# A change to a kernel

A Trainium2 kernel in Tile for eight cores. Each change is traced through the code before it is run; then its result is given, and at the end why.

## The inputs

From the reference program:

~~~python
D_MODEL = 2048
BATCH = 1
SEQ = 256
DEPTH = 1
CHUNK = 64
EPS = 1e-6
GLA_HEADS = 4
GLA_DK = 128
GLA_DV = 256
GLA_GATE_RANK = 16
GLA_GATE_TAU = 16.0
GDN_HEADS = 8
GDN_DK = 128
GDN_DV = 128
GDN_CONV = 4
MIX_WIDTH = GLA_HEADS * GLA_DV + GDN_HEADS * GDN_DV
GLA_QK = GLA_HEADS * GLA_DK
GLA_V = GLA_HEADS * GLA_DV
GDN_QK = GDN_HEADS * GDN_DK
GDN_V = GDN_HEADS * GDN_DV
SPLIT_SIZES = (GLA_QK, GLA_QK, GLA_V, GLA_GATE_RANK, GLA_V,
               GDN_QK, GDN_QK, GDN_V, GDN_HEADS, GDN_HEADS, GDN_V)
IN_COLS = sum(SPLIT_SIZES)
D_FF = ((8 * D_MODEL // 3 + 255) // 256) * 256
kernel_name = "hybrid_gla_gated_deltanet_block"
_drawn_inputs = setup_float32
def setup_float32(seed: int = 0) -> dict:
    key = jax.random.key(0)
    ks = jax.random.split(key, 20)
    f32 = jnp.float32
    def nrm(k, shape, scale):
        return jax.random.normal(k, shape, f32) * scale
    def gain(k, n):
        return 1.0 + 0.02 * jax.random.normal(k, (n,), f32)
    dt = jnp.exp(jax.random.uniform(ks[9], (GDN_HEADS,), f32, np.log(1e-3), np.log(1e-1)))
    dt_bias = dt + jnp.log(-jnp.expm1(-dt))
    return {
        "x": jax.random.normal(ks[0], (BATCH, SEQ, D_MODEL), f32),
        "attn_norm_w": gain(ks[1], D_MODEL),
        "w_in": nrm(ks[2], (D_MODEL, IN_COLS), D_MODEL ** -0.5),
        "gla_gate_w2": nrm(ks[3], (GLA_GATE_RANK, GLA_QK), GLA_GATE_RANK ** -0.5),
        "gla_gate_b": nrm(ks[4], (GLA_QK,), 0.01),
        "gla_norm_w": gain(ks[5], GLA_DV),
        "gdn_conv_w": nrm(ks[6], (GDN_CONV, 2 * GDN_QK + GDN_V), GDN_CONV ** -0.5),
        "gdn_a_log": jnp.log(jax.random.uniform(ks[7], (GDN_HEADS,), f32, 1.0, 16.0)),
        "gdn_dt_bias": dt_bias,
        "gdn_norm_w": gain(ks[8], GDN_DV),
        "w_out": nrm(ks[10], (MIX_WIDTH, D_MODEL), MIX_WIDTH ** -0.5),
        "ffn_norm_w": gain(ks[11], D_MODEL),
        "w_gate": nrm(ks[12], (D_MODEL, D_FF), D_MODEL ** -0.5),
        "w_up": nrm(ks[13], (D_MODEL, D_FF), D_MODEL ** -0.5),
        "w_down": nrm(ks[14], (D_FF, D_MODEL), D_FF ** -0.5),
        "final_norm_w": gain(ks[15], D_MODEL),
    }
def setup_float32(seed=0):
    import zlib
    import numpy as np
    out = dict(_drawn_inputs(seed))
    spreads = {}
    factors = {'gla_gate_b': 8.0,
     'gla_norm_w': 6.693,
     'gdn_norm_w': 7.032,
     'ffn_norm_w': 4.437,
     'final_norm_w': 2.746}
    for name, (base, spread) in spreads.items():
        noise = np.random.default_rng([zlib.crc32(name.encode()), seed]).standard_normal(out[name].shape)
        drawn = base * np.exp(spread * noise) if base else spread * noise
        out[name] = __import__('jax').numpy.asarray(drawn.astype(out[name].dtype))
    for name, factor in factors.items():
        out[name] = (out[name] * factor).astype(out[name].dtype)
    return out
def setup_inputs():
    return {k: jnp.asarray(v).astype(jnp.bfloat16) for k, v in setup_float32(0).items()}
~~~

## The kernel

This version passes the check below. Parts that the changes do not touch are left out, as marked.

~~~python
import numpy as np
import ml_dtypes
import concourse.bass as bass
import concourse.tile as tile
from concourse import mybir
from concourse.replica_groups import get_hbm_peer
BF = mybir.dt.bfloat16
F32 = mybir.dt.float32
ACT = mybir.ActivationFunctionType
OP = mybir.AluOpType
AX = mybir.AxisListType
ALL = ("core_a", "core_b", "hbm")
HALF = ("hbm", "core_a", "core_b")
EPS = 1e-6
NEG = -1.0e9
def input_shard_spec():
    return {
        "gdn_a_log": (ALL,),
        "gdn_dt_bias": (ALL,),
        "x": (None, None, "hbm"),
        "attn_norm_w": ("hbm",),
        "w_in": ("hbm", None),
# ... lines 23 to 32 left out
    def same(n):
        return (r // n) == (c // n)
# ... lines 35 to 50 left out
NCONST = 12
def blk(r):
    return (r % 2) * 4 + r // 2
def kernel(tc, ins, outs):
# ... lines 55 to 59 left out
    with tc.sbuf_pool(name="sb", bufs=1) as sb, tc.psum_pool(name="ps", bufs=8) as psp, tc.sbuf_pool(name="wk", bufs=2) as wk:
        def P(shape, dt=F32, name="ps"):
            return psp.tile(shape, dt, name=name, tag="ps")
        nid = [0]
        def S(shape, dt=BF, name=None, tag=None):
            nid[0] += 1
            return sb.tile(shape, dt, name=name or f"s{nid[0]}", tag=tag or f"t{nid[0]}")
# ... lines 67 to 93 left out
        for j, nm in enumerate(("bk", "bq", "bv", "av")):
# ... lines 95 to 100 left out
        def big(out, in_, lim=3):
            d = nc.sync.dma_start(out=out, in_=in_)
            bigs.append(d)
            if len(bigs) > lim + 1 and lim:
                tc.add_manual_dep(d.ins, bigs[-lim - 1].ins.name, mybir.DependencyInfo(mybir.DependencyClass.Sync, mybir.DependencyReason.DATA), reason="in flight")
            return d
        def loadw(nm, off, n, parts=1):
            wt[nm] = slot[nm]
            q = 8 // parts
            for j in range(parts):
                big(wt[nm][:, j * q:(j + 1) * q, :], win[:, j * q:(j + 1) * q, bass.ds(off, n)])
# ... lines 112 to 141 left out
        tx = {nm: S([128, 256], BF, "tx_" + nm, "tx_" + {"bz": "bk", "ag": "bq"}.get(nm, nm)) for nm in pk_}
        rx = {nm: S([128, 256], BF, "rx_" + nm) for nm in pk_}
# ... lines 144 to 146 left out
        with tc.collective(replica_groups=groups, shared_outs=[t[:] for b in bufs for t in b], sems=24) as cc:
            used = [0]
            def fl(t):
                a = t if isinstance(t, bass.AP) else t[:]
                n = len(a.shape)
                return a if n == 2 or (n == 3 and a.shape[1] == 8) else a.rearrange("p a b -> p (a b)" if n == 3 else "p r a b -> p r (a b)")
            def send(dst, src):
                sem = cc.sems[used[0]]
                used[0] += 1
                n = cc.remote_dma_broadcast_einops(fl(dst), fl(src), remote_sem=sem, repeat="R p f -> S p R f")
                cc.wait_inc(sem, n, acquire=[fl(dst)])
            def p2p(nm):
                sem = cc.sems[used[0]]
                used[0] += 1
                for arm in tc.SwitchCoreId([mybir.EngineType.Pool], n=128):
                    p = get_hbm_peer(arm.pa)
                    cc.remote_dma(rx[nm][:], tx[nm][:], remote_sem=sem, pid=p.peer_pid, routing_id=p.peer_routing_id, dma_engine_mask=p.peer_dma_mask)
                cc.wait_inc(sem, 16, acquire=[rx[nm][:]])
            body(tc, nc, S, P, wk, locals())
def body(tc, nc, S, P, wk, L):
    stc, stn = L["stc"], L["stn"]
    cst, xt, stg, albt, wt, wab, w2, xo, fwb, ins, big = (L[k] for k in "cst xt stg albt wt wab w2 xo fwb ins big".split())
    mx_s, mx_r, h_s, h_r, q_s, q_r, ff_s, ff_r, y_s, y_r, send, out = (L[k] for k in "mx_s mx_r h_s h_r q_s q_r ff_s ff_r y_s y_r send out".split())
    V, A, G, T = nc.vector, nc.scalar, nc.gpsimd, nc.tensor
    tx, rx, p2p = L["tx"], L["rx"], L["p2p"]
    idn = cst[:, IDN, :]
    def mm(o, l, r, st=True, sp=True):
        T.matmul(o, l, r, start=st, stop=sp)
    def act(o, i, f, **k):
        A.activation(out=o, in_=i, func=f, **k)
    def stt(o, a, s, b, o0, o1, **k):
        V.scalar_tensor_tensor(out=o, in0=a, scalar=s, in1=b, op0=o0, op1=o1, **k)
    def vv(o, a, b, op):
        V.tensor_tensor(o, a, b, op)
    def cp(e, o, i):
        if e:
            V.tensor_copy(out=o, in_=i)
        else:
            A.copy(out=o, in_=i)
    def colconst(v, name):
        t = S([128, 1], F32, name)
        V.memset(t[:], v)
        return t
    one1 = S([128, 128], BF, "one1")
    V.memset(one1[:], 1.0)
    def warm(p, n):
        for _ in range(n):
            mm(p, one1[:], one1[:, 0:p.shape[-1]])
# ... lines 195 to 199 left out
    c_one = colconst(1.0, "c_one")
    c_40 = colconst(40.0, "c_40")
# ... lines 202 to 211 left out
    R2 = range(2)
# ... lines 213 to 242 left out
    abp = P([128, 2, 32])
    warm(abp[:, :, :].rearrange("p a b -> p (a b)")[:, 0:64], 10)
    for i in R2:
        for k in range(8):
            mm(abp[:, i], hT[:, k, i * 128:(i + 1) * 128], wab[:, k, :], k == 0, k == 7)
# ... lines 248 to 252 left out
    nea = S([128, 1], F32, "nea")
    def diags(s):
        for j in range(4 * s, 4 * s + 4):
            V.tensor_scalar(diag[:, j, :], idn, pc[:, 16 + j:17 + j], None, OP.mult)
    def params():
        pst = P([128, 5], BF, "pst")
        T.transpose(pst[:], stn[:], idn[0:5, 0:5])
        V.tensor_copy(out=pc[:, 28:33], in_=pst[:])
    def part_items(w, sl, sink, sp=True, w_=0):
        box = {}
        def nth(k):
            def f():
                if k == 0:
                    box["p"] = P([128, 256])
                    warm(box["p"][:, 0:128], w_)
                mm(box["p"][:], w[:, k, sl], hT[:, k, :], k == 0, sp and k == 7)
                if k == 7:
                    sink(box["p"])
            return f
        return [nth(k) for k in range(8)]
    def give(nm, w_=0):
        def f(p):
            A.copy(out=tx[nm][:], in_=p[:])
            p2p(nm)
        return part_items(wt[nm], oth, f, True, w_)
    def keep(nm, post):
        box = {}
        def got():
            mm(box["p"][:], idn, rx[nm][:], False, True)
            post(box["p"])
        return part_items(wt[nm], own, lambda p: box.update(p=p), False) + [got]
    def both(nm):
        def f(p):
            vv(tx[nm][:], p[:], rsb[:], OP.mult)
            p2p(nm)
        return part_items(wt[nm], slice(0, 128), f)
    def run(items):
        for f in items:
            f()
    def pre_post(nm, dst):
        def f(p):
            t = S([128, 260], BF, "pre_" + nm)
            V.memset(t[:, 0:3], 0.0)
            vv(t[:, 3:259], p[:], rsb[:], OP.mult)
            dst[nm] = t
        return f
    def sigm(e, z):
        act(e, z, ACT.Relu, bias=c_40[:])
        act(e, e, ACT.Exp, scale=-1.0, bias=c_40[:])
        act(e, e, ACT.Ln, bias=c_one[:])
        act(e, e, ACT.Exp, scale=-1.0)
    def conv_T(pre, s):
        p = P([128, 256])
        for j in range(4):
            mm(p[:], diag[:, 4 * s + j, :], pre[:, j:j + 256], j == 0, j == 3)
        return p
    pre = {}
    run(give("bk"))
    pstc = P([128, 12], BF, "pstc")
    T.transpose(pstc[:], stc[:], idn[0:12, 0:12])
    V.tensor_copy(out=pc[:, 16:28], in_=pstc[:])
    diags(1)
    K, Q, VV = keep("bk", pre_post("bk", pre)), keep("bq", pre_post("bq", pre)), keep("bv", pre_post("bv", pre))
    run(K[:8])
    rab = S([128, 2, 33], F32, "rab")
    vv(rab[:], tab, rx["ab"][:].rearrange("p (t c) -> p t c", t=2), OP.add)
    rs = S([128, 2], F32, "rs")
    act(rs[:], rab[:, :, 32], ACT.Ln, scale=1.0 / 2048, bias=c_eps[:])
    act(rs[:], rs[:], ACT.Exp, scale=-0.5)
    act(nea[:], albt[:, 0:1], ACT.Exp)
    V.tensor_copy(out=al[:], in_=albt[:])
    V.tensor_scalar(nea[:], nea[:], -1.0, None, OP.mult)
    diags(0)
    abp = rab[:, :, 0:32].rearrange("p t (a b) -> p t a b", b=8)
    ab = S([128, 2, 2], F32, "ab")
    for i in R2:
        V.tensor_scalar(ab[:, i, :], abp[:, i, 0:2, bass.ds(pv_, 1)].rearrange("p a b -> p (a b)"), rs[:, i:i + 1], None, OP.mult)
    V.tensor_scalar(ab[:, :, 0], ab[:, :, 0], al[:, 1:2], None, OP.add)
    V.tensor_scalar(ab[:, :, 1], ab[:, :, 1], -1.0, None, OP.mult)
    sp = S([128, 2, 2], F32, "sp")
    act(sp[:], ab[:], ACT.Abs)
    act(sp[:], sp[:], ACT.Exp, scale=-1.0)
    act(sp[:], sp[:], ACT.Ln, bias=c_one[:])
    QP = give("bq")
    run(QP[:4])
    rsp = P([128, 256])
    for i in range(2):
        mm(rsp[:, i * 128:(i + 1) * 128], rs[:, i:i + 1].to_broadcast([128, 128]), idf)
    rsb = S([128, 256], F32, "rsb")
    V.tensor_copy(out=rsb[:], in_=rsp[:])
    run(QP[4:7])
    run(QP[7:])
    stt(sp[:], ab[:], 0.0, sp[:], OP.max, OP.add)
    gl = S([128, 2], F32, "gl")
    V.tensor_scalar(gl[:], sp[:, :, 0], nea[:], None, OP.mult)
    lnb = S([128, 2, 2], F32, "lnb")
    V.tensor_scalar(lnb[:, 0, :], sp[:, :, 1], -0.5, None, OP.mult)
    V.tensor_scalar(lnb[:, 1, :], sp[:, :, 1], 0.5, None, OP.mult)
    run(K[8:])
    run(Q[:4])
    kz = conv_T(pre["bk"], 1)
    cpp = P([128, 2, 2])
    mm(cpp[:, 0, :], uf, gl[:])
    mm(cpp[:, 1, :], blkf, gl[:])
    ks = S([128, 256], F32, "sg_k", "sgk")
    sigm(ks[:], kz[:])
    cc_ = S([128, 4, 2], F32, "cumc")
    V.tensor_copy(out=cc_[:, 0:2, :], in_=cpp[:])
    vv(cc_[:, 2, :], cc_[:, 0, :], lnb[:, 0, :], OP.subtract)
    vv(cc_[:, 3, :], cc_[:, 0, :], lnb[:, 0, :], OP.add)
    e3 = cc_[:, 3, :]
    e4 = S([128, 2], F32, "e4")
    vv(e4[:], cc_[:, 1, :], cc_[:, 0, :], OP.subtract)
    diags(2)
    xR = []
    def xrow(i):
        xr = P([128, 3, 128])
        for j in range(3):
            mm(xr[:, j, :], gl[:, i:i + 1].to_broadcast([128, 128]), uf, True, j == 0)
            if j:
                mm(xr[:, j, :], lnb[:, j - 1, i:i + 1].to_broadcast([128, 128]), idf, False, True)
        xR.append(xr)
    tEs = S([128, 2, 4, 128], F32, "tE", "xt")
    ex = []
    glast = S([128, 2, 2], F32, "glast")
    def decay_v(i):
        t = tEs[:, i]
        for j, m in ((1, MNS), (2, MNA), (0, MNI)):
            stt(t[:, j, :], xR[i][:, j, :], cc_[:, (0, 2, 3)[j], i:i + 1], cst[:, m, :], OP.subtract, OP.add)
    def decay_a(i):
        t = tEs[:, i]
        e = S([128, 4, 128], BF, f"ex{i}")
        act(e[:, 1, :], t[:, 1, :], ACT.Exp)
        act(e[:, 2, :], t[:, 2, :], ACT.Exp, scale=-1.0)
        ex.append((e, t))
    def decay_b(i):
        e, t = ex[i]
        act(e[:, 0, :], t[:, 0, :], ACT.Exp)
        act(e[:, 3, :], xR[i][:, 0, :], ACT.Exp)
        act(glast[:, i, :], xR[i][:, 0, 63:128:64], ACT.Exp)
    xrow(0)
    run(Q[4:8])
    BV = give("bv")
    run(BV[:7])
    decay_v(0)
    k2 = S([128, 256], BF, "k2")
    vv(k2[:], kz[:], ks[:], OP.mult)
    ksq = S([128, 256], BF, "ksq")
    vv(ksq[:], k2[:], k2[:], OP.mult)
    kn = P([128, 256])
    mm(kn[:], one1[:], ksq[:])
    xrow(1)
    rk = S([128, 256], F32, "rk", "zt_bz")
    act(rk[:], kn[:], ACT.Ln, bias=c_eps[:])
    act(rk[:], rk[:], ACT.Exp, scale=-0.5)
    decay_a(0)
    run(BV[7:])
    kT = S([128, 256], BF, "kT")
    vv(kT[:], k2[:], rk[:], OP.mult)
    MA, m8, X, offs = [], [], [], []
    def gram(i):
        t0, t1 = i * 128, (i + 1) * 128
        gp = P([128, 128])
        mm(gp[:], kT[:, t0:t1], kT[:, t0:t1])
        return gp
    def grams(i, gp):
        ma = S([128, 2, 128], BF, f"MA{i}")
        vv(ma[:], ex[i][0][:, 1:3, :], gp[:].unsqueeze(1).to_broadcast([128, 2, 128]), OP.mult)
        MA.append(ma)
        m = S([128, 2, 128], BF, f"m8{i}")
        vv(m[:], ma[:], cst[:, M8, :].unsqueeze(1).to_broadcast([128, 2, 128]), OP.mult)
        m8.append(m)
        x0 = S([128, 2, 128], BF, f"X0{i}", f"XA{i}")
        vv(x0[:], idn.unsqueeze(1).to_broadcast([128, 2, 128]), m[:], OP.subtract)
        X.append(x0)
    gps = [gram(0), gram(1)]
    decay_v(1)
    grams(0, gps[0])
    decay_a(1)
    ktp = P([128, 2, 128], BF)
    for i in R2:
        T.transpose(ktp[:, i, :], kT[:, i * 128:(i + 1) * 128], idn)
    grams(1, gps[1])
    ktok = S([128, 2, 128], BF, "ktok")
    skb = S([128, 2], F32, "skb")
    skd = S([128, 2], F32, "skd")
    hb = S([128, 2], F32, "hb")
    lrt = S([128, 2, 16], BF, "lrt")
    lrT = S([16, 256], BF, "lrT")
    A.copy(out=ktok[:], in_=ktp[:])
    def lr_tr():
        for i in R2:
            act(lrt[:, i, :], abp[:, i, 2:4, :].rearrange("p a b -> p (a b)"), ACT.Copy, scale=rs[:, i:i + 1])
        lrp = P([16, 256], BF, "lrp")
        for i in R2:
            T.transpose(lrp[:, i * 128:(i + 1) * 128], lrt[:, i, :], idn)
        A.copy(out=lrT[:], in_=lrp[:])
    def small():
        act(skb[:], e3, ACT.Exp)
        act(skd[:], e4[:], ACT.Exp)
        act(hb[:], lnb[:, 0, :], ACT.Exp)
    def kd_fin():
        for i in R2:
            act(rhs[:, i, 128:256], ktok[:, i, :], ACT.Copy, scale=skb[:, i:i + 1])
            act(kd[:, i, :], ktok[:, i, :], ACT.Copy, scale=skd[:, i:i + 1])
    run(VV[:8])
    early.__exit__(None, None, None)
    late = tc.manual_schedule(engines={mybir.EngineType.PE, mybir.EngineType.Pool})
    late.__enter__()
    rhs = S([128, 2, 256], BF, "rhs")
    kd = S([128, 2, 128], BF, "kd")
    todo = []
    def fill(n):
        while todo and (n > 0 or isinstance(todo[0], tuple)):
            f = todo.pop(0)
            if isinstance(f, tuple):
                f[0]()
            else:
                f()
                n -= 1
    qT = S([128, 256], BF, "qT")
    qsq = S([128, 256], BF, "qsq")
    vt = S([128, 2, 128], BF, "vt")
    at, qd = [None] * 2, [None] * 2
    zc = {}
    def q_conv():
        zc["q"] = conv_T(pre["bq"], 0)
        zc["qe"] = S([128, 256], F32, "sg_q", "sgq")
        sigm(zc["qe"][:], zc["q"][:])
    def q_fin():
        vv(qT[:], zc["q"][:], zc["qe"][:], OP.mult)
        G.tensor_tensor(qsq[:], qT[:], qT[:], OP.mult)
    def v_conv(i):
        if i == 0:
            zc["v"] = P([128, 2, 128])
        for j in range(4):
            mm(zc["v"][:, i, :], pre["bv"][:, i * 128 + j:i * 128 + j + 128], diag[:, 8 + j, :], j == 0, j == 3)
        if i == 1:
            zc["ve"] = S([128, 256], F32, "sg_v", "sgv")
            sigm(zc["ve"][:], zc["v"][:].rearrange("p a b -> p (a b)"))
    def v_fin():
        vv(vt[:].rearrange("p a b -> p (a b)"), zc["v"][:].rearrange("p a b -> p (a b)"), zc["ve"][:], OP.mult)
    def attn_q():
        for i in R2:
            t0, t1 = i * 128, (i + 1) * 128
            gp = P([128, 128])
            mm(gp[:], kT[:, t0:t1], qT[:, t0:t1])
            a = S([128, 128], BF, f"attn{i}")
            vv(a[:], gp[:], ex[i][0][:, 0, :], OP.mult)
            at[i] = a
            q = S([128, 128], BF, f"qd{i}")
            G.tensor_tensor(q[:], qT[:, t0:t1], ex[i][0][:, 3, :], OP.mult)
            qd[i] = q
    gk = S([128, 256], BF, "gk")
    gq = S([128, 256], BF, "gq")
    va = S([128, 2, 256], BF, "va")
    def av_items(i):
        box = {}
        def nth(k):
            def f():
                if k == 0:
                    box["p"] = P([128, 256])
                pv = box["p"]
                mm(pv[:], hT[:, k, i * 128:(i + 1) * 128], wt["av"][:, k, :], k == 0, k == 7)
                if k == 7:
                    act(tx["av"][:, i * 256:(i + 1) * 256], pv[:], ACT.Copy, scale=rs[:, i:i + 1])
                    if i == 1:
                        p2p("av")
            return f
        return [nth(k) for k in range(8)]
    def av_fin():
        for hh, o in enumerate((hv * 128, (1 - hv) * 128)):
            vv(va[:, :, hh * 128:(hh + 1) * 128], tx["av"][:].rearrange("p (i c) -> p i c", i=2)[:, :, bass.ds(o, 128)], rx["av"][:].rearrange("p (i c) -> p i c", i=2)[:, :, bass.ds(o, 128)], OP.add)
    la, cum, D = {}, {}, {}
    I16 = 1.0 / 16
    def gla_gate():
        zp = P([128, 256])
        mm(zp[:], w2[:], lrT[:])
        zz = S([128, 256], F32, "glz", "glz")
        act(zz[:], zp[:], ACT.Identity, bias=pc[:, 28:29])
        ez = S([128, 256], F32, "glez", "glez")
        act(ez[:], zp[:], ACT.Abs, bias=pc[:, 28:29])
        act(ez[:], ez[:], ACT.Exp, scale=-1.0)
        act(ez[:], ez[:], ACT.Ln, bias=c_one[:])
        la[0], la[1] = ez, zz
    def gla_gate2():
        ez, zz = la[0], la[1]
        stt(ez[:], zz[:], 0.0, ez[:], OP.min, OP.subtract)
    def gla_cum():
        c = S([128, 256], F32, "gla_cum")
        V.tensor_tensor_scan(out=c[:], data0=rmask[:], data1=la[0][:], initial=0.0, op0=OP.mult, op1=OP.add)
        c32 = c[:].rearrange("p (b t) -> p b t", t=32)
        c64 = c[:].rearrange("p (b t) -> p b t", t=64)
        dA = S([128, 256], F32, "dA", "dA")
        G.tensor_tensor(dA[:].rearrange("p (b t) -> p b t", t=32), c32, c32[:, :, 15:16].to_broadcast([128, 8, 32]), OP.subtract)
        dB = S([128, 256], F32, "dB", "dB")
        G.tensor_tensor(dB[:].rearrange("p (b t) -> p b t", t=64), c64, c64[:, :, 31:32].to_broadcast([128, 4, 64]), OP.subtract)
        dL = S([128, 256], F32, "dL")
        G.tensor_tensor(dL[:].rearrange("p (b t) -> p b t", t=64), c64[:, :, 63:64].to_broadcast([128, 4, 64]), c64, OP.subtract)
        D.update(c=c, dA=dA, dB=dB, dL=dL)
    def gla_exp():
        dB = D["dB"]
        act(dB[:], dB[:], ACT.Abs)
        for nm in ("eL", "eq", "ek", "eB"):
            D[nm] = S([128, 256], BF, nm)
        D["ec"] = S([128, 256], F32, "ec")
    def gla_ex(nm, src, sc):
        return (lambda: act(D[nm][:], D[src][:], ACT.Exp, scale=sc),)
    qA = S([128, 256], BF, "qA")
    kA = S([128, 256], BF, "kA")
    cB = S([128, 256], BF, "cB")
    qE = S([128, 256], BF, "qE")
    kD = S([128, 256], BF, "kD")
    kdt = S([128, 2, 128], BF, "kdt")
    v4 = lambda t: t[:].rearrange("p (b h t) -> p b h t", h=2, t=32)
    def gk_fin():
        vv(gk[:], tx["ak"][:], rx["ak"][:], OP.add)
        vv(kD[:], gk[:], D["eL"][:], OP.mult)
        vv(kA[:], gk[:], D["ek"][:], OP.mult)
    def gk_fin2():
        G.tensor_tensor(v4(cB)[:, :, 0, :], v4(gk)[:, :, 0, :], v4(D["eB"])[:, :, 0, :], OP.mult)
    def gq_fin():
        vv(gq[:], tx["aq"][:], rx["aq"][:], OP.add)
        vv(qA[:], gq[:], D["eq"][:], OP.mult)
        G.tensor_tensor(v4(cB)[:, :, 1, :], v4(gq)[:, :, 1, :], v4(D["eB"])[:, :, 1, :], OP.mult)
        G.tensor_tensor(qE[:], gq[:], D["ec"][:], OP.mult)
    def kd_tr():
        kdp = P([128, 2, 128], BF)
        for i in R2:
            T.transpose(kdp[:, i, :], kD[:, i * 128:(i + 1) * 128], idn)
        V.tensor_copy(out=kdt[:], in_=kdp[:])
    gsc = [None] * 2
    def gla_sc(i):
        t0, t1 = i * 128, (i + 1) * 128
        sp_ = P([128, 2, 128])
        mm(sp_[:, 0, :], kA[:, t0:t1], qA[:, t0:t1])
        mm(sp_[:, 1, :], cB[:, t0:t1], cB[:, t0:t1])
        sc0 = S([128, 2, 128], BF, f"sc0{i}")
        vv(sc0[:], sp_[:], cst[:, GD:GD + 2, :], OP.mult)
        sc = S([128, 128], BF, f"gsc{i}")
        vv(sc[:], sc0[:, 0, :], sc0[:, 1, :], OP.add)
        gsc[i] = sc
    GS = [None]
    def gla_state(n):
        i, r0 = n // 2, (n % 2) * 64
        npp = P([128, 256])
        mm(npp[:], kdt[r0:r0 + 64, i, :], va[r0:r0 + 64, i, :])
        Sn = S([128, 256], BF, f"GS{n + 1}")
        if n == 0:
            V.tensor_copy(out=Sn[:], in_=npp[:])
        else:
            stt(Sn[:], GS[n][:], D["ec"][:, n * 64 + 63:n * 64 + 64], npp[:], OP.mult, OP.add)
        GS.append(Sn)
    ola = [None] * 2
    def gla_o(i):
        op = P([128, 2, 128])
        for hh in range(2):
            mm(op[:, hh, :], va[:, i, hh * 128:(hh + 1) * 128], gsc[i][:], True, False)
            for c in range(2):
                n = 2 * i + c
                if n:
                    mm(op[:, hh, c * 64:c * 64 + 64], GS[n][:, hh * 128:(hh + 1) * 128], qE[:, n * 64:n * 64 + 64], False, c == 1)
        ola[i] = op
    gates = {}
    def gate_post(nm):
        def f(p):
            zt = S([128, 256], F32, "zt_" + nm, {"bz": "zt_bz", "ag": "sgv"}[nm])
            vv(zt[:], p[:], rsb[:], OP.mult)
            e = S([128, 256], F32, "e_" + nm, {"bz": "sbr", "ag": None}[nm])
            sigm(e[:], zt[:])
            gates[nm] = (zt, e)
        return f
    wcols = {"bz": 30, "ag": 29}
    def gate_fin(nm):
        zt, e = gates[nm]
        stt(zt[:], zt[:], pc[:, wcols[nm]:wcols[nm] + 1], e[:], OP.mult, OP.mult)
    def fin_a(s, i):
        if s:
            o = wk.tile([128, 128], BF, name="osq", tag="osq")
            act(o[:], ogp[i][:], ACT.Square)
            return [(ones[:], o[:]), (onesq[:], qsq[:, i * 128:i * 128 + 128])]
        o = wk.tile([128, 2, 128], BF, name="osq2", tag="osq2")
        act(o[:], ola[i][:], ACT.Square)
        return [(ones2[:], o[:, 0, :]), (ones2[:], o[:, 1, :])]
    vpp = {}
    def fin_b(s, i, sqs):
        vpp[s, i] = P([128, 128])
        for j, (l, r_) in enumerate(sqs):
            mm(vpp[s, i][:], l, r_, j == 0, j == 1)
    rst = {}
    def fin_c(s, i):
        rst[s, i] = wk.tile([128, 128], F32, name="rst", tag="rst")
        act(rst[s, i][:], vpp[s, i][:], ACT.Ln, bias=(c_beps if s else c_geps)[:])
        act(rst[s, i][:], rst[s, i][:], ACT.Exp, scale=-0.5)
    def fin_d(s, i):
        r = rst[s, i]
        vv(r[:], r[:], gates["bz" if s else "ag"][0][:, i * 128:(i + 1) * 128], OP.mult)
        vv(mx_s[i][s][:], ogp[i][:] if s else ola[i][:, 0, :], r[:], OP.mult)
        send(mx_r[i][s], mx_s[i][s])
    ogp = []
    Z, AG = keep("bz", gate_post("bz")), keep("ag", gate_post("ag"))
    fq = {}
    def one(f):
        return (f,)
    def gfin(f, *a):
        return (lambda: f(*a),)
    AK, AQ, BZ, BG, VA0, VA1 = both("ak"), both("aq"), give("bz"), give("ag"), av_items(0), av_items(1)
    todo += AK[:6] + [Q[8], one(small)] + AK[6:] + [lr_tr, one(lambda: decay_b(0)), one(lambda: decay_b(1)), params, one(kd_fin), q_conv] + AQ + VV[8:] + [gla_gate, lambda: v_conv(0), lambda: v_conv(1)] + BG[:3] + [(q_fin,), attn_q, (gla_gate2,), (gla_cum,)] + BG[3:]
    todo += [(v_fin,), (gla_exp,), gla_ex("eL", "dL", I16), gla_ex("ek", "dA", -I16)]
    todo += VA0[:4] + [gla_ex("eq", "dA", I16)] + VA0[4:] + [(gk_fin,)] + VA1[:2] + [gla_ex("eB", "dB", -I16)] + VA1[2:4] + [gla_ex("ec", "c", I16)] + VA1[4:6] + [(gk_fin2,), (gq_fin,)] + VA1[6:] + [kd_tr]
    todo += BZ + [lambda: gla_sc(0), lambda: gla_sc(1)] + AG + [(av_fin,), lambda: gla_state(0), lambda: gla_state(1)] + Z[:3] + [one(lambda: gate_fin("ag")), lambda: gla_state(2)] + Z[3:5]
    todo += [lambda: gla_o(0), one(lambda: fq.update(a=fin_a(0, 0))), lambda: gla_o(1), one(lambda: fq.update(b=fin_a(0, 1))), lambda: fin_b(0, 0, fq["a"]), gfin(fin_c, 0, 0), lambda: fin_b(0, 1, fq["b"]), gfin(fin_c, 0, 1), gfin(fin_d, 0, 0)]
    todo += Z[5:] + [gfin(fin_d, 0, 1)]
    for i in R2:
        o = []
        for k in (O16, O32, O64):
            t = S([128, 128], BF, f"off{k}{i}")
            G.tensor_tensor(t[:], MA[i][:, 1, :], cst[:, k, :], OP.mult)
            o.append(t)
        offs.append(o)
    F = 2
    m2, m4 = [], []
    for i in R2:
        fill(F)
        p2 = P([128, 2, 128])
# ... lines 678 to 680 left out
        cp(i, t[:], p2[:])
        m2.append(t)
    for i in R2:
        fill(F)
        p4 = P([128, 4, 128])
# ... lines 686 to 691 left out
        cp(i, t[:], p4[:])
        m4.append(t)
    for i in R2:
        fill(F)
        p8 = P([128, 2, 128])
# ... lines 697 to 701 left out
        if i:
            vv(t[:], p8[:], m4[i][:, 2:4, :], OP.add)
        else:
            A.copy(out=t[:], in_=p8[:])
        X[i] = t
    for lv in range(3):
        last = lv == 2
        zs = []
        for i in R2:
            fill(F)
            pz = P([128, 128])
            mm(pz[:], offs[i][lv][:], X[i][:, 0, :])
            z = S([128, 128], BF, f"zz{lv}{i}")
            if i:
                V.tensor_copy(out=z[:], in_=pz[:])
            else:
                act(z[:], pz[:], ACT.Copy, scale=-1.0)
            zs.append(z)
        for i in R2:
            fill(F)
            n = 1 if last else 2
            pw = P([128, 2, 128])
            if not i:
                mm(pw[:, 0:n, :], idn, X[i][:, 0:n, :], True, False)
            mm(pw[:, 0, :], X[i][:, 1, :], zs[i][:], i == 1, last or i == 1)
            if not last:
                mm(pw[:, 1, :], zs[i][:], X[i][:, 1, :], i == 1, True)
            t = S([128, 2, 128], BF, f"X{3 + lv}{i}", f"X{'ABC'[lv]}{i}")
            if i:
                vv(t[:, 0:n, :], X[i][:, 0:n, :], pw[:, 0:n, :], OP.subtract)
            else:
                A.copy(out=t[:, 0:n, :], in_=pw[:, 0:n, :])
            X[i] = t
    F = 4
    for i in R2:
        V.tensor_scalar(rhs[:, i, 0:128], vt[:, i, :], hb[:, i:i + 1], None, OP.mult)
    Ss = [None]
    uws = []
    for i in R2:
        fill(F)
        up = P([128, 256])
        mm(up[:], X[i][:, 0, :], rhs[:, i, :])
        uw = S([128, 256], BF, f"uw{i}")
        if i:
            V.tensor_scalar(uw[:], up[:], hb[:, i:i + 1], None, OP.mult)
        else:
            act(uw[:], up[:], ACT.Copy, scale=hb[:, i:i + 1])
        uws.append(uw)
    WqT = []
    for i in R2:
        fill(F)
        wq = P([128, 128])
        mm(wq[:], uws[i][:, 128:256], at[i][:])
        t = S([128, 128], BF, f"WqT{i}")
        vv(t[:], qd[i][:], wq[:], OP.subtract)
        WqT.append(t)
    McT = [None]
    for n in (1, 2):
        i, r0 = n // 2, (n % 2) * 64
        pm = P([128, 128])
        mm(pm[:], uws[i][r0:r0 + 64, 128:256], kd[r0:r0 + 64, i, :])
        t = S([128, 128], BF, f"McT{n}")
        stt(t[:], idn, glast[:, i, n % 2:n % 2 + 1], pm[:], OP.mult, OP.subtract)
        McT.append(t)
    for n in range(3):
        fill(F)
        i, r0 = n // 2, (n % 2) * 64
        np_ = P([128, 128])
        mm(np_[:], kd[r0:r0 + 64, i, :], uws[i][r0:r0 + 64, 0:128], True, n == 0)
        if n > 0:
            mm(np_[:], McT[n][:], Ss[n][:], False, True)
        Sn = S([128, 128], BF, f"Sb{n + 1}")
        cp(n % 2, Sn[:], np_[:])
        Ss.append(Sn)
    for i in R2:
        fill(F)
        op = P([128, 128])
        mm(op[:], uws[i][:, 0:128], at[i][:], True, False)
        for c in range(2):
            n = 2 * i + c
            if n:
                mm(op[:, c * 64:c * 64 + 64], Ss[n][:], WqT[i][:, c * 64:c * 64 + 64], False, c == 1)
        ogp.append(op)
    fill(len(todo))
    gate_fin("bz")
    wo = S([128, 16, 256], BF, "wo", "xt")
    wov = ins["w_out"][:, :].rearrange("(k p) c -> p k c", p=128)
    for j in range(4):
        big(wo[:, 4 * j:4 * j + 4, :], wov[:, 4 * j:4 * j + 4, :])
    wg0 = [S([128, 16, 384], BF, f"{w}0") for w in ("w_gate", "w_up")]
    w1 = S([128, 16, 2, 320], BF, "wgu1", "W1")
    wsrc = [ins[w][:, :].rearrange("(k p) c -> p k c", p=128) for w in ("w_gate", "w_up")]
    for w in range(2):
        for q in range(4):
            big(wg0[w][:, 4 * q:4 * q + 4, :], wsrc[w][:, 4 * q:4 * q + 4, 0:384], 3)
    sq2 = [fin_a(1, i) for i in R2]
    for i in R2:
        fin_b(1, i, sq2[i])
    for i in R2:
        fin_c(1, i)
    for i in R2:
        fin_d(1, i)
    ht, rs2, rs2b, hFs = [], [], [], []
    wps = []
    for i in R2:
        p = P([128, 2, 128])
        warm(p[:, 0, :], 12)
        for b in range(2):
            mm(p[:, b, :], xo[:, i, b * 128:(b + 1) * 128], idn, b == 0, False)
        for b in range(2):
            for r in range(8):
                mm(p[:, b, :], wo[:, r, b * 128:(b + 1) * 128], mx_r[i][0][:, r, :], False, False)
        wps.append(p)
    for i in R2:
        p = wps[i]
        for b in range(2):
            for r in range(8):
                mm(p[:, b, :], wo[:, 8 + r, b * 128:(b + 1) * 128], mx_r[i][1][:, r, :], False, b == 1 and r == 7)
        hw = V.tensor_tensor(h_s[i][:], p[:], pc[:, 31:33].unsqueeze(2).to_broadcast([128, 2, 128]), OP.mult)
        send(h_r[i], h_s[i])
        hF = S([128, 2, 128], F32, f"hF{i}", ["glz", "glez"][i])
        A.copy(out=hF[:], in_=p[:])
        hFs.append(hF)
    for i in R2:
        pt = P([128, 256])
        for b in range(2):
            T.transpose(pt[:, b * 128:(b + 1) * 128], hFs[i][:, b, :], idf)
        hj = S([128, 256], BF, f"hj{i}")
        act(hj[:], pt[:], ACT.Square, accum_out=q_s[i][:])
        send(q_r[i], q_s[i])
        h = S([128, 256], F32, f"ht{i}", ["sgk", "sgq"][i])
        V.tensor_copy(out=h[:], in_=pt[:])
        ht.append(h)
    for w in range(2):
        for q in range(4):
            d = big(w1[:, 4 * q:4 * q + 4, w, :], wsrc[w][:, 4 * q:4 * q + 4, 384:704], 3)
            tc.add_manual_dep(d.ins, hw.ins.name, mybir.DependencyInfo(mybir.DependencyClass.Sync, mybir.DependencyReason.DATA), reason="after the sends")
    wd = S([128, 8, 5, 256], BF, "wd", "W2")
    wdh = S([128, 4, 256], BF, "wdh", "junk")
    wdv = ins["w_down"][:, :].rearrange("(r f) c -> r f c", r=8)
    for r in range(8):
        big(wd[:, r, :, :], wdv[r, 0:640, :].rearrange("(j p) c -> p j c", p=128), 2)
    for par in range(2):
        big(wdh[par * 64:par * 64 + 64], wdv[par:8:2, 640:704, :].rearrange("r p c -> p r c"), 2)
    def rms2(i):
        r2 = S([128, 1], F32, f"rs2{i}")
        V.tensor_reduce(out=r2[:], in_=q_r[i][:].rearrange("p r t -> p t r"), axis=AX.X, op=OP.add)
        V.tensor_scalar(r2[:], r2[:], 1.0 / 2048, EPS, OP.mult, OP.add)
        G.tensor_tensor(r2[:], r2[:], nhalf[:, 0:1], OP.pow)
        rp = P([128, 128])
        mm(rp[:], r2[:].to_broadcast([128, 128]), idf)
        rb = S([128, 128], F32, f"rs2b{i}")
        V.tensor_copy(out=rb[:], in_=rp[:])
        rs2.append(r2)
        rs2b.append(rb)
    for i in R2:
        V.memset(ff_s[i][1][64:128, 2, :], 0.0)
        pend = []
        for j in range(6):
            n = 128 if j < 5 else 64
            p = P([128, 2, 128])
            if i == 0 and j == 3:
                wt5 = S([128, 16, 128], BF, "wt5", "hT")
                for w in range(2):
                    G.tensor_copy(out=wt5[:, :, w * 64:w * 64 + 64], in_=w1[:, :, w, 256:320])
            if j < 5:
                for w in range(2):
                    for k in range(16):
                        kk = 2 * blk(k // 2) + k % 2
                        lw = wg0[w][:, kk, j * 128:(j + 1) * 128] if j < 3 else w1[:, kk, w, (j - 3) * 128:(j - 2) * 128]
                        mm(p[:, w, :], lw, h_r[i][:, k // 2, k % 2, :], k == 0, k == 15)
            else:
                for k in range(16):
                    mm(p[:, 0, :], wt5[:, 2 * blk(k // 2) + k % 2, :], h_r[i][:, k // 2, k % 2, :], k == 0, k == 15)
            pend.append((j, n, p))
            if j == 0:
                continue
# ... lines 879 to 881 left out
            for j, n, p in pend:
                t = wk.tile([128, 128], F32, name="gt", tag="gt")
                vv(t[0:n, :], p[0:n, 0, :], rb[0:n, :], OP.mult)
                si = A.activation(out=t[0:n, :], in_=t[0:n, :], func=ACT.Silu)
                vv(ff_s[i][j // 3][0:n, j % 3, :], t[0:n, :], p[:, 1, :] if j < 5 else p[64:128, 0, :], OP.mult)
                if j % 3 == 2:
                    send(ff_r[i][j // 3], ff_s[i][j // 3])
            pend = []
    pl = A.preload_act_table_set("natural_log_exp_and_others")
    if pl is not None:
        tc.add_manual_dep(pl.ins, si.ins.name, mybir.DependencyInfo(mybir.DependencyClass.NoSync, mybir.DependencyReason.DATA), reason="after silu")
    late.__exit__(None, None, None)
    tail = tc.manual_schedule(engines={mybir.EngineType.PE, mybir.EngineType.Pool, mybir.EngineType.DVE, mybir.EngineType.Activation})
    tail.__enter__()
    yo2 = S([128, 2, 8, 256], BF, "yo", "hT")
    pieces = [(0, 0, 256), (1, 0, 128), (1, 128, 256)]
    pks = {}
    def down_mm(t, start):
        i, c0, c1 = pieces[t]
        p = P([128, 256])
        for j in range(5):
            for r in range(8):
                mm(p[:, 0:c1 - c0], ff_r[i][j // 3][:, r, j % 3, :], wd[:, r, j, c0:c1], j + r == 0, False)
        if c0 == 0:
            pks[i] = S([128, 4, 128], BF, f"pk{i}", ["glz", "glez"][i])
# ... lines 907 to 911 left out
    def down_out(t, p):
        i, c0, c1 = pieces[t]
        n = c1 - c0
        yt = S([128, n], F32, f"yt{t}", ["dA", "dB", "dL"][t])
        stt(yt[:], p[:, 0:n], rs2[i][:], ht[i][:, c0:c1], OP.mult, OP.add)
        yj = S([128, n], BF, f"yj{t}", "yj")
        zq = S([128, 1], F32, f"zq{t}")
        act(yj[:], yt[:], ACT.Square, accum_out=zq[:])
        vv(y_s[t][:, 0:n], yt[:], fwb[:, c0:c1], OP.mult)
        V.tensor_copy(out=y_s[t][:, n:n + 1], in_=zq[:])
        vv(y_s[t][:, n + 1:n + 2], zq[:], y_s[t][:, n:n + 1], OP.subtract)
        send(y_r[t], y_s[t])
    r3 = [S([128, 1], F32, f"rs3{i}") for i in R2]
    r3b = S([128, 1], F32, "rs3b")
    def rms3(i):
        act(r3[i][:], r3[i][:], ACT.Ln, scale=1.0 / 2048, bias=c_eps[:])
        act(r3[i][:], r3[i][:], ACT.Exp, scale=-0.5)
    def ssum(o, t, n):
        V.tensor_reduce(out=o[:], in_=y_r[t][:, :, n:n + 2], axis=AX.XY, op=OP.add)
    def ov(i, q0, q1):
        return out[0, i * 128:(i + 1) * 128, :].rearrange("p (e x) -> p e x", e=2)[:, :, q0 * 256:q1 * 256]
    def yo(i, q0, q1):
        return yo2[:, i].rearrange("p (e q) b -> p e (q b)", e=2)[:, :, q0 * 256:q1 * 256]
    def scale(e, t, q0, q1):
        i, c0, c1 = pieces[t]
        o = yo2[:, i, :, c0:c1].rearrange("p (e q) b -> p q e b", e=2)[:, q0:q1]
        a = y_r[t][:, 2 * q0:2 * q1, 0:c1 - c0].rearrange("p (q e) b -> p q e b", e=2)
        if e:
            V.tensor_scalar(o, a, r3[i][:], None, OP.mult)
        else:
            act(o, a, ACT.Copy, scale=r3[i][:])
# ... lines 943 to 966 left out
~~~

## The check

Each version is built for the chip and then run in the instruction-level simulator with its race detector on. The run must end, and the outputs must be finite and agree with the reference within bounds. A version can fail by a data race, a semaphore race, a deadlock, NaN or inf, wrong values, a read of memory that it has not written, or a refusal by the build. The simulator fills memory that was never written with NaN and refuses most reads of bytes that still belong to an earlier tile. Tile gives a tile its slot at its first write; tiles of one tag take their slots in the order in which the code first writes them, while other ready work may be reordered; a deadlock over slots is found when the kernel is built.

## Change 1, to the kernel above

~~~diff
--- before.py
+++ after.py
@@ -301,8 +301,9 @@
         act(e, e, ACT.Exp, scale=-1.0, bias=c_40[:])
         act(e, e, ACT.Ln, bias=c_one[:])
         act(e, e, ACT.Exp, scale=-1.0)
-    def conv_T(pre, s):
+    def conv_T(pre, s, w_=0):
         p = P([128, 256])
+        warm(p[:, 0:128], w_)
         for j in range(4):
             mm(p[:], diag[:, 4 * s + j, :], pre[:, j:j + 256], j == 0, j == 3)
         return p
@@ -322,7 +323,6 @@
     act(nea[:], albt[:, 0:1], ACT.Exp)
     V.tensor_copy(out=al[:], in_=albt[:])
     V.tensor_scalar(nea[:], nea[:], -1.0, None, OP.mult)
-    diags(0)
     abp = rab[:, :, 0:32].rearrange("p t (a b) -> p t a b", b=8)
     ab = S([128, 2, 2], F32, "ab")
     for i in R2:
@@ -342,15 +342,16 @@
     V.tensor_copy(out=rsb[:], in_=rsp[:])
     run(QP[4:7])
     run(QP[7:])
+    run(K[8:])
     stt(sp[:], ab[:], 0.0, sp[:], OP.max, OP.add)
     gl = S([128, 2], F32, "gl")
     V.tensor_scalar(gl[:], sp[:, :, 0], nea[:], None, OP.mult)
     lnb = S([128, 2, 2], F32, "lnb")
     V.tensor_scalar(lnb[:, 0, :], sp[:, :, 1], -0.5, None, OP.mult)
     V.tensor_scalar(lnb[:, 1, :], sp[:, :, 1], 0.5, None, OP.mult)
-    run(K[8:])
+    diags(0)
     run(Q[:4])
-    kz = conv_T(pre["bk"], 1)
+    kz = conv_T(pre["bk"], 1, 4)
     cpp = P([128, 2, 2])
     mm(cpp[:, 0, :], uf, gl[:])
     mm(cpp[:, 1, :], blkf, gl[:])
@@ -393,12 +394,12 @@
     xrow(0)
     run(Q[4:8])
     BV = give("bv")
-    run(BV[:7])
-    decay_v(0)
+    run(BV[:4])
     k2 = S([128, 256], BF, "k2")
     vv(k2[:], kz[:], ks[:], OP.mult)
     ksq = S([128, 256], BF, "ksq")
     vv(ksq[:], k2[:], k2[:], OP.mult)
+    decay_v(0)
     kn = P([128, 256])
     mm(kn[:], one1[:], ksq[:])
     xrow(1)
@@ -406,7 +407,7 @@
     act(rk[:], kn[:], ACT.Ln, bias=c_eps[:])
     act(rk[:], rk[:], ACT.Exp, scale=-0.5)
     decay_a(0)
-    run(BV[7:])
+    run(BV[4:])
     kT = S([128, 256], BF, "kT")
     vv(kT[:], k2[:], rk[:], OP.mult)
     MA, m8, X, offs = [], [], [], []
@@ -451,16 +452,13 @@
         act(skb[:], e3, ACT.Exp)
         act(skd[:], e4[:], ACT.Exp)
         act(hb[:], lnb[:, 0, :], ACT.Exp)
-    def kd_fin():
-        for i in R2:
-            act(rhs[:, i, 128:256], ktok[:, i, :], ACT.Copy, scale=skb[:, i:i + 1])
-            act(kd[:, i, :], ktok[:, i, :], ACT.Copy, scale=skd[:, i:i + 1])
+    rhs = S([128, 2, 256], BF, "rhs")
+    kd = S([128, 2, 128], BF, "kd")
+    kdf = [(lambda o=o, sc=sc, i=i: act(o[:, i], ktok[:, i, :], ACT.Copy, scale=sc[:, i:i + 1])) for i in R2 for o, sc in ((rhs[:, :, 128:256], skb), (kd, skd))]
     run(VV[:8])
     early.__exit__(None, None, None)
-    late = tc.manual_schedule(engines={mybir.EngineType.PE, mybir.EngineType.Pool})
+    late = tc.manual_schedule(engines={mybir.EngineType.PE, mybir.EngineType.Pool, mybir.EngineType.DVE, mybir.EngineType.Activation})
     late.__enter__()
-    rhs = S([128, 2, 256], BF, "rhs")
-    kd = S([128, 2, 128], BF, "kd")
     todo = []
     def fill(n):
         while todo and (n > 0 or isinstance(todo[0], tuple)):
@@ -478,7 +476,12 @@
     def q_conv():
         zc["q"] = conv_T(pre["bq"], 0)
         zc["qe"] = S([128, 256], F32, "sg_q", "sgq")
-        sigm(zc["qe"][:], zc["q"][:])
+        act(zc["qe"][:], zc["q"][:], ACT.Relu, bias=c_40[:])
+    def sg(nm):
+        def f(j):
+            e = zc[nm + "e"][:]
+            act(e, e, (ACT.Exp, ACT.Ln, ACT.Exp)[j], **(dict(scale=-1.0, bias=c_40[:]), dict(bias=c_one[:]), dict(scale=-1.0))[j])
+        return [(lambda j=j: f(j),) for j in range(3)]
     def q_fin():
         vv(qT[:], zc["q"][:], zc["qe"][:], OP.mult)
         G.tensor_tensor(qsq[:], qT[:], qT[:], OP.mult)
@@ -489,7 +492,7 @@
             mm(zc["v"][:, i, :], pre["bv"][:, i * 128 + j:i * 128 + j + 128], diag[:, 8 + j, :], j == 0, j == 3)
         if i == 1:
             zc["ve"] = S([128, 256], F32, "sg_v", "sgv")
-            sigm(zc["ve"][:], zc["v"][:].rearrange("p a b -> p (a b)"))
+            act(zc["ve"][:], zc["v"][:].rearrange("p a b -> p (a b)"), ACT.Relu, bias=c_40[:])
     def v_fin():
         vv(vt[:].rearrange("p a b -> p (a b)"), zc["v"][:].rearrange("p a b -> p (a b)"), zc["ve"][:], OP.mult)
     def attn_q():
@@ -532,9 +535,11 @@
         act(zz[:], zp[:], ACT.Identity, bias=pc[:, 28:29])
         ez = S([128, 256], F32, "glez", "glez")
         act(ez[:], zp[:], ACT.Abs, bias=pc[:, 28:29])
-        act(ez[:], ez[:], ACT.Exp, scale=-1.0)
-        act(ez[:], ez[:], ACT.Ln, bias=c_one[:])
         la[0], la[1] = ez, zz
+    def gla_g1():
+        act(la[0][:], la[0][:], ACT.Exp, scale=-1.0)
+    def gla_g2():
+        act(la[0][:], la[0][:], ACT.Ln, bias=c_one[:])
     def gla_gate2():
         ez, zz = la[0], la[1]
         stt(ez[:], zz[:], 0.0, ez[:], OP.min, OP.subtract)
@@ -565,17 +570,18 @@
     kD = S([128, 256], BF, "kD")
     kdt = S([128, 2, 128], BF, "kdt")
     v4 = lambda t: t[:].rearrange("p (b h t) -> p b h t", h=2, t=32)
-    def gk_fin():
-        vv(gk[:], tx["ak"][:], rx["ak"][:], OP.add)
-        vv(kD[:], gk[:], D["eL"][:], OP.mult)
-        vv(kA[:], gk[:], D["ek"][:], OP.mult)
-    def gk_fin2():
-        G.tensor_tensor(v4(cB)[:, :, 0, :], v4(gk)[:, :, 0, :], v4(D["eB"])[:, :, 0, :], OP.mult)
-    def gq_fin():
-        vv(gq[:], tx["aq"][:], rx["aq"][:], OP.add)
-        vv(qA[:], gq[:], D["eq"][:], OP.mult)
-        G.tensor_tensor(v4(cB)[:, :, 1, :], v4(gq)[:, :, 1, :], v4(D["eB"])[:, :, 1, :], OP.mult)
-        G.tensor_tensor(qE[:], gq[:], D["ec"][:], OP.mult)
+    gkf = [
+        lambda: vv(gk[:], tx["ak"][:], rx["ak"][:], OP.add),
+        lambda: vv(kD[:], gk[:], D["eL"][:], OP.mult),
+        lambda: vv(kA[:], gk[:], D["ek"][:], OP.mult),
+        lambda: G.tensor_tensor(v4(cB)[:, :, 0, :], v4(gk)[:, :, 0, :], v4(D["eB"])[:, :, 0, :], OP.mult),
+    ]
+    gqf = [
+        lambda: vv(gq[:], tx["aq"][:], rx["aq"][:], OP.add),
+        lambda: vv(qA[:], gq[:], D["eq"][:], OP.mult),
+        lambda: G.tensor_tensor(v4(cB)[:, :, 1, :], v4(gq)[:, :, 1, :], v4(D["eB"])[:, :, 1, :], OP.mult),
+        lambda: G.tensor_tensor(qE[:], gq[:], D["ec"][:], OP.mult),
+    ]
     def kd_tr():
         kdp = P([128, 2, 128], BF)
         for i in R2:
@@ -619,7 +625,8 @@
             zt = S([128, 256], F32, "zt_" + nm, {"bz": "zt_bz", "ag": "sgv"}[nm])
             vv(zt[:], p[:], rsb[:], OP.mult)
             e = S([128, 256], F32, "e_" + nm, {"bz": "sbr", "ag": None}[nm])
-            sigm(e[:], zt[:])
+            zc[nm + "e"] = e
+            act(e[:], zt[:], ACT.Relu, bias=c_40[:])
             gates[nm] = (zt, e)
         return f
     wcols = {"bz": 30, "ag": 29}
@@ -657,12 +664,25 @@
     def gfin(f, *a):
         return (lambda: f(*a),)
     AK, AQ, BZ, BG, VA0, VA1 = both("ak"), both("aq"), give("bz"), give("ag"), av_items(0), av_items(1)
-    todo += AK[:6] + [Q[8], one(small)] + AK[6:] + [lr_tr, one(lambda: decay_b(0)), one(lambda: decay_b(1)), params, one(kd_fin), q_conv] + AQ + VV[8:] + [gla_gate, lambda: v_conv(0), lambda: v_conv(1)] + BG[:3] + [(q_fin,), attn_q, (gla_gate2,), (gla_cum,)] + BG[3:]
-    todo += [(v_fin,), (gla_exp,), gla_ex("eL", "dL", I16), gla_ex("ek", "dA", -I16)]
-    todo += VA0[:4] + [gla_ex("eq", "dA", I16)] + VA0[4:] + [(gk_fin,)] + VA1[:2] + [gla_ex("eB", "dB", -I16)] + VA1[2:4] + [gla_ex("ec", "c", I16)] + VA1[4:6] + [(gk_fin2,), (gq_fin,)] + VA1[6:] + [kd_tr]
-    todo += BZ + [lambda: gla_sc(0), lambda: gla_sc(1)] + AG + [(av_fin,), lambda: gla_state(0), lambda: gla_state(1)] + Z[:3] + [one(lambda: gate_fin("ag")), lambda: gla_state(2)] + Z[3:5]
-    todo += [lambda: gla_o(0), one(lambda: fq.update(a=fin_a(0, 0))), lambda: gla_o(1), one(lambda: fq.update(b=fin_a(0, 1))), lambda: fin_b(0, 0, fq["a"]), gfin(fin_c, 0, 0), lambda: fin_b(0, 1, fq["b"]), gfin(fin_c, 0, 1), gfin(fin_d, 0, 0)]
-    todo += Z[5:] + [gfin(fin_d, 0, 1)]
+    def weave(pe, free):
+        free = [f if isinstance(f, tuple) else (f,) for f in free]
+        o, k = [], 0
+        for n_, f in enumerate(pe):
+            o.append(f)
+            while k < len(free) and k * len(pe) < (n_ + 1) * len(free):
+                o.append(free[k])
+                k += 1
+        return o + free[k:]
+    db = [lambda i=i: decay_b(i) for i in R2]
+    todo += [Q[8]] + AK[:2] + [VV[8], one(small)] + AK[2:4] + [q_conv] + weave(AK[4:] + [lambda: v_conv(0), lambda: v_conv(1)] + AQ[:2], sg("q")) + [one(q_fin)]
+    todo += [lr_tr] + weave(AQ[2:] + [params], sg("v")) + [one(db[0]), attn_q, one(v_fin), gla_gate]
+    todo += weave(BG, [gla_g1, gla_g2, gla_gate2, kdf[0], gla_cum, kdf[1], db[1], kdf[2]])
+    todo += weave(VA0 + VA1, [kdf[3], gkf[0], gqf[0], gla_exp, gla_ex("eL", "dL", I16), gla_ex("ek", "dA", -I16), gkf[1], gla_ex("eq", "dA", I16), gkf[2], gla_ex("eB", "dB", -I16), gqf[1], gla_ex("ec", "c", I16), gkf[3], gqf[2], gqf[3]])
+    todo += BZ[:4] + [kd_tr] + BZ[4:] + AG[:4] + [lambda: gla_sc(0)] + AG[4:8] + [lambda: gla_sc(1), one(av_fin), AG[8]]
+    todo += weave(Z[:4] + [lambda: gla_state(0)] + Z[4:8] + [lambda: gla_state(1), Z[8]], sg("ag")) + [one(lambda: gate_fin("ag")), lambda: gla_state(2)]
+    todo += weave([lambda: gla_o(0), lambda: gla_o(1)], sg("bz"))
+    todo += [one(lambda: fq.update(a=fin_a(0, 0))), one(lambda: fq.update(b=fin_a(0, 1))), lambda: fin_b(0, 0, fq["a"]), lambda: fin_b(0, 1, fq["b"])]
+    todo += [gfin(fin_c, 0, 0), gfin(fin_c, 0, 1), gfin(fin_d, 0, 0), gfin(fin_d, 0, 1)]
     for i in R2:
         o = []
         for k in (O16, O32, O64):
@@ -732,7 +752,7 @@
             else:
                 A.copy(out=t[:, 0:n, :], in_=pw[:, 0:n, :])
             X[i] = t
-    F = 4
+    F = 5
     for i in R2:
         V.tensor_scalar(rhs[:, i, 0:128], vt[:, i, :], hb[:, i:i + 1], None, OP.mult)
     Ss = [None]
@@ -794,6 +814,9 @@
     for w in range(2):
         for q in range(4):
             big(wg0[w][:, 4 * q:4 * q + 4, :], wsrc[w][:, 4 * q:4 * q + 4, 0:384], 3)
+    for w in range(2):
+        for q in range(4):
+            big(w1[:, 4 * q:4 * q + 4, w, :], wsrc[w][:, 4 * q:4 * q + 4, 384:704], 2)
     sq2 = [fin_a(1, i) for i in R2]
     for i in R2:
         fin_b(1, i, sq2[i])
@@ -832,15 +855,13 @@
         h = S([128, 256], F32, f"ht{i}", ["sgk", "sgq"][i])
         V.tensor_copy(out=h[:], in_=pt[:])
         ht.append(h)
-    for w in range(2):
-        for q in range(4):
-            d = big(w1[:, 4 * q:4 * q + 4, w, :], wsrc[w][:, 4 * q:4 * q + 4, 384:704], 3)
-            tc.add_manual_dep(d.ins, hw.ins.name, mybir.DependencyInfo(mybir.DependencyClass.Sync, mybir.DependencyReason.DATA), reason="after the sends")
     wd = S([128, 8, 5, 256], BF, "wd", "W2")
     wdh = S([128, 4, 256], BF, "wdh", "junk")
     wdv = ins["w_down"][:, :].rearrange("(r f) c -> r f c", r=8)
     for r in range(8):
-        big(wd[:, r, :, :], wdv[r, 0:640, :].rearrange("(j p) c -> p j c", p=128), 2)
+        d = big(wd[:, r, :, :], wdv[r, 0:640, :].rearrange("(j p) c -> p j c", p=128), 2)
+        if r < 4:
+            tc.add_manual_dep(d.ins, hw.ins.name, mybir.DependencyInfo(mybir.DependencyClass.Sync, mybir.DependencyReason.DATA), reason="after the sends")
     for par in range(2):
         big(wdh[par * 64:par * 64 + 64], wdv[par:8:2, 640:704, :].rearrange("r p c -> p r c"), 2)
     def rms2(i):
~~~

### Trace

1. The diff, in order.
 - `conv_T` gains `w_`; warm matmuls go into its own PSUM tile's columns 0:128.
 - `diags(0)` and `run(K[8:])` move: K[8:] up, `diags(0)` down before `run(Q[:4])`. `conv_T(pre["bk"], 1, 4)` warms four times.
 - `BV` splits at 4 instead of 7; `decay_v(0)` moves behind `ksq`.
 - `kd_fin` becomes four lambdas `kdf`; `rhs` and `kd` are created earlier.
 - `late` now puts DVE and Activation under manual schedule too.
 - `sigm` for q, v, ag, bz is split into a Relu plus three `sg` items; `gla_gate` is split into `gla_g1`, `gla_g2`; `gk_fin`/`gq_fin` become lists `gkf`/`gqf`.
 - `todo` is rebuilt with `weave`; `decay_b` becomes `db[0]`, `db[1]`.
 - F becomes 5 in the second phase.
 - The `w1` loads move before `sq2`, without the `hw` dependency; the first four `wd` loads get that dependency.

2. `conv_T` warm: does the warm result contaminate the convolution? `warm` calls `mm` with start true and stop true, and the first convolution matmul has `j == 0`, so it starts a fresh group over all 256 columns. The Trainium skill's PSUM page states that a first matmul clears the bank's bits and overwrites. The warm values vanish.

3. Moves before `late`. K[8] calls `pre_post`, which needs `rsb`; `rsb` is written before `run(QP[4:7])`, still ahead of the moved K[8:]. `kz` needs `pre["bk"]` and `diags(1)`, both earlier. `diags(0)` is first read by `q_conv`, inside `todo`. `decay_v(0)` needs `xR[0]` and `cc_`, both earlier, and `decay_a(0)` still follows it. These moves keep their producers ahead.

4. `kdf` closures: do they bind late? `o=o, sc=sc, i=i` are defaults, so each of the four keeps its own. `o[:, i]` of `rhs[:, :, 128:256]` is [128, 128], the same shape as `ktok[:, i, :]`. The sources `skb`, `skd` come from `small`.

5. Counting `todo` items that are not tuples, since `fill(n)` counts only those: 1 is Q[8]; 2-3 are AK[0:2]; 4 is VV[8], followed by `small`; 5-6 are AK[2:4]; 7 is `q_conv`; 8-15 are AK[4:], `v_conv` 0 and 1, AQ[:2], woven with `sg("q")`, then `q_fin`; 16 is `lr_tr`; 17-23 are AQ[2:] and `params`, woven with `sg("v")`; then tuple `db[0]`; 24 is `attn_q`; tuple `v_fin`; 25 is `gla_gate`; 26-33 are BG; 34-49 are VA0 and VA1.

6. Chain against fill. F = 2 over 2 + 2 + 2 + 12 = 18 fills gives 36 items before `F = 5`. Then `rhs[:, i, 0:128]` reads `vt` (after item 24) and `hb` (after item 4); both are written. `up` reads all of `rhs`: in the VA weave, n_ = 0 gives 0 < 15, so `kdf[3]` follows item 34. In the BG weave, eight free items against eight PE items puts one after each: `gla_g1` 26, `gla_g2` 27, `gla_gate2` 28, `kdf[0]` 29, `gla_cum` 30, `kdf[1]` 31, `db[1]` 32, `kdf[2]` 33. The chain's own reads (`at`, `glast`, `kd`) come after item 36 and close.

7. Does every reader of `decay_b`'s results come after its writer? `decay_b(i)` is the printed writer of `act(e[:, 0, :], t[:, 0, :], ACT.Exp)` and `act(e[:, 3, :], xR[i][:, 0, :], ACT.Exp)`. `attn_q`, which the diff leaves alone, runs `for i in R2:` with `vv(a[:], gp[:], ex[i][0][:, 0, :], OP.mult)` and `G.tensor_tensor(q[:], qT[:, t0:t1], ex[i][0][:, 3, :], OP.mult)`.
 - Trip i = 0: `db[0]` stands directly before `attn_q`, so ex0 planes 0 and 3 are written.
 - Trip i = 1: `db[1]` stands after item 32, while `attn_q` is item 24. At that point ex1 has had only `decay_a(1)`, which writes planes 1 and 2.
 - Could another line fill planes 0 and 3? ex1 is `S([128, 4, 128], BF, f"ex{i}")`, whose tag is the unique `t{nid}`; `grams` only reads planes 1:3. No printed line does.
 - Could scheduling put the write first? The read is traced before the write, so the later Activation write is a write after a read and must wait for it. DVE and Pool are also in code order here.
 So `at[1]` and `qd[1]` are computed from 2 × 128 columns never written. In the kernel before the change both `decay_b` items preceded `attn_q`.

8. What does the machine see? The DVE multiply for i = 1 reads plane 0 of ex1, which holds NaN fill; the Pool multiply likewise reads plane 3. The tile has a slot already, because `decay_a(1)` wrote it, so this is no missing allocation. It is a read of unwritten bytes, ordered against the later write and hence not a race. NaN would follow into `at[1]`, then `WqT[1]`, then `ogp[1]`.

9. Remaining places, briefly. PSUM slots: at the start of `late` xR0, xR1, the Q box and the VV box are live. Around item 13 these are xR0, xR1, zc q and zc v; AQ makes five, and a chain tile six. Near the end, two `ola`, two `ogp` and two `vpp` make six. Eight slots suffice, so the longer life of xR1 causes no deadlock.

10. Name check for `sg`: `zc["age"]` is set in `gate_post` at AG[8] (item 69), before the Z weave with `sg("ag")`; `zc["bze"]` is set at Z[8], before the weave with `sg("bz")`; `qe` and `ve` are set in `q_conv` and `v_conv(1)`. The GLA list has `gla_cum` before `gla_exp`, eL before `gkf[1]`, ek before `gkf[2]`, eq before `gqf[1]`, eB before `gkf[3]` and `gqf[2]`, ec before `gqf[3]`. All hold. `gla_state(2)` comes before `gla_o(1)`, which needs GS[3].

11. Weight loads: `w1` is declared before the moved loop, and its readers come later in `rms2`'s section. Dropping the `hw` edge removes only a pacing dependency on printed lines. Who last used tag "W1" is in left-out kernel lines; nothing is built on that.

12. Weighing. The only fault found is step 7, and it is met on every schedule: `attn_q` at i = 1 uses planes 0 and 3 of ex1 eight PE items before `db[1]` writes them. It should be met as a read of never-written memory; the nearest alternative label is NaN, which that read would produce in `at[1]`. No deadlock or race was found ahead of it. The forecast is a failure by an unwritten read.

Verdict before the run: it reads memory that it has not written, or goes out of bounds (chance of passing: 4 in 100).

### Result

The version read memory that it had not written, or went out of bounds.

~~~text
concourse.bass_interp.WorkerFailure: Worker process crashed during simulation: 1 (exit code 1), 2 (exit code 1), 3 (exit code 1), 4 (exit code 1), 5 (exit code 1), 6 (exit code 1), 7 (exit code 1), 8 (exit code 1)
Worker 1 raised RuntimeError: Attempt to read data for sbuf tensor ex1_1010 (id: 101) accessed memory that's uninitialized
(The other workers' errors are in this exception's `raised`, and on stderr.)
~~~

## Trying a fix

Step 7 found this fault: `ex1_1010` in the message is the tile named `f"ex{i}"` for i = 1, holding only planes 1 and 2 when `attn_q` reads planes 0 and 3. Its writer `db[1]` has to stand before `attn_q` in `todo`, beside `db[0]`, and leave the BG weave.

~~~diff
--- before.py
+++ after.py
@@ -676,6 +676,6 @@
     db = [lambda i=i: decay_b(i) for i in R2]
     todo += [Q[8]] + AK[:2] + [VV[8], one(small)] + AK[2:4] + [q_conv] + weave(AK[4:] + [lambda: v_conv(0), lambda: v_conv(1)] + AQ[:2], sg("q")) + [one(q_fin)]
-    todo += [lr_tr] + weave(AQ[2:] + [params], sg("v")) + [one(db[0]), attn_q, one(v_fin), gla_gate]
-    todo += weave(BG, [gla_g1, gla_g2, gla_gate2, kdf[0], gla_cum, kdf[1], db[1], kdf[2]])
+    todo += [lr_tr] + weave(AQ[2:] + [params], sg("v")) + [one(db[0]), one(db[1]), attn_q, one(v_fin), gla_gate]
+    todo += weave(BG, [gla_g1, gla_g2, gla_gate2, kdf[0], gla_cum, kdf[1], kdf[2]])
     todo += weave(VA0 + VA1, [kdf[3], gkf[0], gqf[0], gla_exp, gla_ex("eL", "dL", I16), gla_ex("ek", "dA", -I16), gkf[1], gla_ex("eq", "dA", I16), gkf[2], gla_ex("eB", "dB", -I16), gqf[1], gla_ex("ec", "c", I16), gkf[3], gqf[2], gqf[3]])
     todo += BZ[:4] + [kd_tr] + BZ[4:] + AG[:4] + [lambda: gla_sc(0)] + AG[4:8] + [lambda: gla_sc(1), one(av_fin), AG[8]]
~~~

Both trips of `attn_q` now find planes 0 and 3 written. `db[1]` is a tuple, so the count of non-tuple items is unchanged; the seven free BG items fall after items 26 to 32, keeping their order. xR1 is released earlier, which eases PSUM. The GLA, gate and `kdf` producers still precede their readers. What remains is a fault hidden by the crash, in slot order on the newly manual engines or in the moved `w1` loads. Chance of passing: 86 in 100.

The patched version passed the check.

The pass confirms that with `one(db[1])` ahead of `attn_q` nothing unwritten is read, and that the crash hid no second fault that the check reports; the patched version was not run on a chip. The patch cures the fault. It gives up only the placing of `db[1]` among the BG items, and `kdf[2]` now follows item 32 instead of 33.

## Why change 1 failed

Tile orders conflicting accesses as the code issues them, so a write issued behind a read of the same bytes waits for that read and cannot feed it; that rule settled the case. Before the change both `decay_b` items stood in `todo` ahead of `attn_q`.

A chip would be harmed (not run): the multiplies would take whatever bytes lay there, and `at[1]` and `qd[1]` feed the output.

The trace in hindsight. The forecast was right, by the true cause. Step 7 decided it, and recounting the lists gives the same places.

Step 9 holds: `Q[8]` and `VV[8]` have run by item 13, so the four tiles named there are right, and AQ[0], item 14, makes five. Step 6 names the wrong item for `rhs`: `kdf[3]` writes `kd`, and the last write of `rhs[:, :, 128:256]` is `kdf[2]`, after item 33; its conclusion stands.

Step 11 left open who held tag "W1" before, since those lines are left out. The result settles the doubt between an unwritten read and NaN. The failing version was built and reached the simulation, which bears out step 9's finding of no deadlock over slots. The patched version keeps the moved `w1` loads and passes, which bears on step 11, in the simulator only.

To carry over. When a queued work list is reordered and a per-index producer is split, check that every consumer still stands behind the producer of each index and each plane that it reads.
